# A change to a kernel

A Trainium2 kernel in Tile. Each change is traced through the code before it is run; then its result is given, and at the end why.

## The inputs

From the reference program:

~~~python
D_MODEL = 2048
BATCH = 1
SEQ = 256
DEPTH = 1
MEM_LEN = 256
D_FF = 5632
CONV_CH = 1536
CONV_WIDTH = 31
MLA_HEADS = 12
Q_LORA = 512
KV_LORA = 512
QK_NOPE = 128
QK_ROPE = 64
QK_DIM = QK_NOPE + QK_ROPE
V_HEAD = 128
MEM_HEADS = 4
MEM_HEAD_DIM = 256
N_BRANCH = 3
ROPE_THETA = 10000.0
EPS = 1e-6
Q_BLOCK = 128
IN_SIZES = (2 * CONV_CH, Q_LORA, KV_LORA, QK_ROPE, MEM_HEADS * MEM_HEAD_DIM, N_BRANCH * D_MODEL)
IN_COLS = 2 * CONV_CH + Q_LORA + KV_LORA + QK_ROPE + MEM_HEADS * MEM_HEAD_DIM + N_BRANCH * D_MODEL
kernel_name = "hybrid_gated_conformer_mla_memory_layer"
_first_inputs = setup_inputs
~~~

The reference program's inputs, by name, type and shape:

~~~text
x: float32 [1, 256, 2048]
mem: float32 [1, 256, 2048]
positions: int32 [1, 256]
g_ffn1: float32 [1, 2048]
w_ffn1_gu: float32 [1, 2048, 11264]
w_ffn1_down: float32 [1, 5632, 2048]
g_mix: float32 [1, 2048]
w_in: float32 [1, 2048, 11328]
b_gate: float32 [1, 6144]
conv_w: float32 [1, 31, 1536]
conv_b: float32 [1, 1536]
conv_ln_g: float32 [1, 1536]
conv_ln_b: float32 [1, 1536]
w_conv_out: float32 [1, 1536, 2048]
g_q_a: float32 [1, 512]
w_uq: float32 [1, 512, 2304]
g_kv_a: float32 [1, 512]
w_ukv: float32 [1, 512, 3072]
g_qnorm: float32 [1, 192]
g_knorm: float32 [1, 192]
w_mla_out: float32 [1, 1536, 2048]
g_mem: float32 [1, 2048]
w_mem_kv: float32 [1, 2048, 2048]
g_mqnorm: float32 [1, 256]
g_mknorm: float32 [1, 256]
w_mem_out: float32 [1, 1024, 2048]
w_out: float32 [1, 2048, 2048]
g_ffn2: float32 [1, 2048]
w_ffn2_gu: float32 [1, 2048, 11264]
w_ffn2_down: float32 [1, 5632, 2048]
~~~

## The kernel

This version passes the check below. Parts that the changes do not touch are left out, as marked.

~~~python
import heapq
import math
from contextlib import ExitStack
import numpy as np
import concourse.bass as bass
import concourse.tile as tile
from concourse import mybir
from concourse._compat import with_exitstack
from concourse.masks import make_identity
F32 = mybir.dt.float32
F32R = mybir.dt.float32r
I32 = mybir.dt.int32
AF = mybir.ActivationFunctionType
ALU = mybir.AluOpType
AX = mybir.AxisListType
P = 128
D = 2048
S = 256
D_FF = 5632
CONV_CH = 1536
CONV_W = 31
HEADS = 12
QK_NOPE = 128
QK_ROPE = 64
QK_DIM = 192
MEM_HEADS = 4
MEM_HD = 256
LORA = 512
EPS = 1e-6
ROPE_THETA = 10000.0
CB = 512
NCB = D // CB
PAD = CONV_W - 1
IN_CONV = 0
IN_CQ = 2 * CONV_CH
IN_CKV = IN_CQ + LORA
IN_KPE = IN_CKV + LORA
IN_MQ = IN_KPE + QK_ROPE
IN_GATE = IN_MQ + MEM_HEADS * MEM_HD
MASKED = -1.0e30
MAGIC = float(1.5 * 2.0 ** 23)
NB_RAW = 4
NB_H = 5
NB_L = 5
NB_GEN = 32
def split_const(value, widths):
    parts, rest = [], value
    for w in widths:
        e = math.floor(math.log2(abs(rest)))
        q = 2.0 ** (e - w + 1)
        part = math.floor(rest / q) * q
        parts.append(float(part))
        rest -= part
    parts.append(float(np.float32(rest)))
    return parts
def inv_freqs():
    return (ROPE_THETA ** (-np.arange(0, QK_ROPE, 2) / QK_ROPE)).astype(np.float32)
class Layer:
    def __init__(self, ctx, tc, d, out):
        self.tc, self.nc, self.d, self.out = tc, tc.nc, d, out
        pool = lambda **kw: ctx.enter_context(tc.tile_pool(**kw))
        self.cst = pool(name="cst", bufs=1)
        self.wp = pool(name="wp", bufs=1)
        self.gp = pool(name="gp", bufs=NB_GEN)
        self.sp = pool(name="sp", bufs=2)
        self.dp = pool(name="dp", bufs=1, space=bass.MemoryType.DRAM)
        self.accp = pool(name="accp", bufs=4, space=bass.MemoryType.PSUM)
        self.mp = pool(name="mp", bufs=4, space=bass.MemoryType.PSUM)
        self.n = 0
        self.clock = 0.0
        self.due = []
        self.pin = True
    def nm(self, s):
        self.n += 1
        return f"{s}_{self.n}"
    def gen(self, shape, dt=F32, name="g"):
        return self.gp.tile([P] + list(shape), dt, tag="gen", name=self.nm(name))
    def const(self, shape, dt=F32, name="c"):
        n = self.nm(name)
        return self.cst.tile(shape, dt, tag=n, name=n)
    def small(self, shape, name="st"):
        return self.sp.tile([P] + list(shape), F32, tag="small", bufs=24, name=self.nm(name))
    def acc(self):
        return self.accp.tile([P, CB], F32, tag="acc", name=self.nm("acc"))
    def misc(self):
        return self.mp.tile([P, CB], F32, tag="misc", name=self.nm("misc"))
    def junk(self):
        return self.sp.tile([P, CB], F32, tag="junk", bufs=2, name=self.nm("junk"))
    def defer(self, chunks, fn):
        self.n += 1
        heapq.heappush(self.due, (self.clock + chunks, self.n, fn))
    def tick(self, chunks):
        self.clock += chunks
        while self.due and self.due[0][0] <= self.clock:
            heapq.heappop(self.due)[2]()
    def until(self, ready):
        while not ready():
            heapq.heappop(self.due)[2]()
    def flush(self):
        self.until(lambda: not self.due)
    def pinned(self, ins, pin=False):
        return self.tc.keep_in_program_order(ins) if pin or self.pin else ins
    def chunk(self, W, k0, kk, c0, N):
        nc = self.nc
        raw = self.wp.tile([P, kk, N], F32, tag="raw", bufs=NB_RAW, name=self.nm("raw"))
        nc.sync.dma_start(out=raw, in_=W[k0 * P:(k0 + kk) * P, c0:c0 + N].rearrange("(k p) c -> p k c", p=P))
        wh = self.wp.tile([P, kk, N], F32R, tag="wh", bufs=NB_H, name=self.nm("wh"))
        self.pinned(nc.scalar.copy(wh, raw))
        wl = self.wp.tile([P, kk, N], F32R, tag="wl", bufs=NB_L, name=self.nm("wl"))
        self.pinned(nc.vector.tensor_tensor(out=wl, in0=raw, in1=wh.bitcast(F32), op=ALU.subtract))
        return wh, wl
    def linear(self, W, c0, N, xT, nk, before=None):
        nc = self.nc
        ps = [self.acc()[:, :N] for _ in range(2)]
        step = max(2, 1024 // N)
        k0s = list(range(0, nk, step))
        if before is not None:
            k0s.insert(1, 1)
        for k0, k1 in zip(k0s, k0s[1:] + [nk]):
            if before is not None:
                before(k0)
            kk = k1 - k0
            wh, wl = self.chunk(W, k0, kk, c0, N)
            for j in range(kk):
                kt = k0 + j
                xh, xl = xT(kt)
                st, sp = kt == 0, kt == nk - 1
                for tt in range(2):
                    t = slice(tt * P, tt * P + P)
                    nc.tensor.matmul(ps[tt], xh[:, t], wh[:, j, :], start=st, stop=False)
                    nc.tensor.matmul(ps[tt], xl[:, t], wh[:, j, :], start=False, stop=False)
                    nc.tensor.matmul(ps[tt], xh[:, t], wl[:, j, :], start=False, stop=sp)
            self.tick(kk * N / 1024.0)
        return ps
    def rsqrt_mean(self, ss, n, dim, out=None):
        gp = self.nc.gpsimd
        v = self.small([n], "v")
        gp.tensor_scalar(out=v, in0=ss, scalar1=1.0 / dim, scalar2=EPS, op0=ALU.mult, op1=ALU.add)
        r = self.small([n], "r") if out is None else out
        gp.tensor_tensor(out=r, in0=v, in1=self.mhalf[:, :n], op=ALU.pow)
        return r
    def sumsq(self, acc_ap, src, scale=1.0, pin=False):
        j = self.junk()
        shp = src.shape
        n = 1
        for s in shp[1:]:
            n *= s
        self.pinned(self.nc.scalar.activation(out=j[:, :n], in_=src, func=AF.Square, scale=scale,
                                              accum_out=acc_ap), pin)
    def split_from(self, h, l, src, scale=None):
        nc = self.nc
        if scale is None:
            nc.scalar.copy(h, src)
            nc.vector.tensor_tensor(out=l, in0=src, in1=h.bitcast(F32), op=ALU.subtract)
        else:
            nc.scalar.activation(out=h, in_=src, func=AF.Identity, scale=scale)
            nc.vector.scalar_tensor_tensor(out=l, in0=src, scalar=scale, in1=h.bitcast(F32),
                                           op0=ALU.mult, op1=ALU.subtract)
    def block_T(self, src, gain, delay=0.0, step=0.0):
        nc = self.nc
        t = {"left": 2}
        def piece(j0):
            if j0 == 0:
                t["h"] = self.gen([4, S], F32R, "tH")
                t["l"] = self.gen([4, S], F32R, "tL")
            h, l = t["h"], t["l"]
            ps = self.misc().rearrange("p (j t) -> p j t", j=2)
            for j in range(2):
                for tt in range(2):
                    nc.tensor.transpose(ps[:, j, tt * P:(tt + 1) * P],
                                        src[:, tt, (j0 + j) * P:(j0 + j + 1) * P], self.ident)
            g0 = gain(j0)
            if g0 is None or isinstance(g0, float):
                self.split_from(h[:, j0:j0 + 2, :], l[:, j0:j0 + 2, :], ps, g0)
            else:
                for j in range(2):
                    self.split_from(h[:, j0 + j, :], l[:, j0 + j, :], ps[:, j, :], gain(j0 + j))
            t["left"] -= 1
        for i in range(2):
            if delay + i * step > 0:
                self.defer(delay + i * step, lambda i=i: piece(2 * i))
            else:
                piece(2 * i)
        return t
    def xT_fn(self, blocks):
        def get(kt):
            t = blocks[kt // 4]
            self.until(lambda: t["left"] < 2 - kt % 4 // 2)
            return t["h"][:, kt % 4, :], t["l"][:, kt % 4, :]
        return get
    def stats(self, xs, dim, delay, step=1.0, pin=False, t=None):
        t = {} if t is None else t
        ss = self.small([2, len(xs)], "ss")
        def one(c):
            for tt in range(2):
                self.sumsq(ss[:, tt, c:c + 1], xs[c][:, tt], pin=pin)
        def last():
            t["r"] = self.finish_stats(ss, dim)
        for c in range(len(xs)):
            self.defer(delay + step * c, lambda c=c: one(c))
        self.defer(delay + step * len(xs), last)
        return t
    def get(self, t, key="r"):
        self.until(lambda: key in t)
        return t[key]
    def setup(self):
        nc, d = self.nc, self.d
        self.ident = self.const([P, P], name="ident")
        make_identity(nc, self.ident)
        self.mhalf = self.const([P, 16], name="mhalf")
        nc.gpsimd.memset(self.mhalf, -0.5)
    def load_gains(self, rows, name, eng):
        nc = self.nc
        total = sum(r.shape[0] // P for r in rows)
        st = self.junk()
        o, spans = 0, []
        for r in rows:
            n = r.shape[0] // P
            eng.dma_start(out=st[o:o + n, :P], in_=r.rearrange("(n p) -> n p", p=P))
            spans.append((o, n))
            o += n
        ps = self.misc()
        self.pinned(nc.tensor.transpose(ps[:, :total], st[:total, :P], self.ident[:total, :total]), name == "gains")
        cols = self.const([P, total], name=name)
        nc.scalar.copy(cols, ps[:, :total])
        return [cols[:, a:a + n] for a, n in spans]
    def setup_mixer(self):
        nc, d = self.nc, self.d
        (self.g_mix, self.g_ffn2, self.g_mem, self.ln_g, self.ln_b, self.cv_b, self.g_q_a, self.g_kv_a,
         gqn, gkn, gmq, gmk) = self.load_gains(
            [d["g_mix"], d["g_ffn2"], d["g_mem"], d["conv_ln_g"], d["conv_ln_b"], d["conv_b"], d["g_q_a"],
             d["g_kv_a"], d["g_qnorm"][0:P], d["g_knorm"][0:P], d["g_mqnorm"], d["g_mknorm"]], "gains", nc.gpsimd)
        self.g_nope = self.const([P, 1], name="g_nope")
        nc.vector.tensor_tensor(out=self.g_nope, in0=gqn, in1=gkn, op=ALU.mult)
        self.g_mm = self.const([P, 2], name="g_mm")
        nc.vector.tensor_tensor(out=self.g_mm, in0=gmq, in1=gmk, op=ALU.mult)
        self.cw = self.const([P, 12, CONV_W], name="cw")
        for b in range(3):
            st = self.junk()
            nc.gpsimd.dma_start(out=st[:CONV_W, :], in_=d["conv_w"][:, b * CB:(b + 1) * CB])
            ps = self.misc()
            for j in range(4):
                self.pinned(nc.tensor.transpose(ps[:, j * CONV_W:(j + 1) * CONV_W], st[:CONV_W, j * P:(j + 1) * P],
                                                self.ident[:CONV_W, :CONV_W]), True)
            nc.vector.tensor_copy(self.cw[:, 4 * b:4 * b + 4, :].rearrange("p a b -> p (a b)"),
                                  ps[:, :4 * CONV_W])
        self.mask = self.const([P, S], name="mask")
        nc.gpsimd.memset(self.mask, 0.0)
        nc.gpsimd.affine_select(out=self.mask, in_=self.mask, compare_op=ALU.is_ge, fill=MASKED, base=P,
                                pattern=[[-1, S]], channel_multiplier=1)
        self.ones = self.const([P, P], name="ones")
        nc.gpsimd.memset(self.ones, 1.0)
        self.eps = self.const([P, 1], name="eps")
        nc.gpsimd.memset(self.eps, EPS)
        self.rope_tables()
    def rope_tables(self):
# ... lines 257 to 267 left out
        W = self.gen([16, 2, H2], F32, "rope")
# ... lines 269 to 272 left out
        TWO_PI = 2.0 * math.pi
        BIG = 4096.0 * TWO_PI
        def nearest(out, src, per):
            v.tensor_scalar(out=fl(out), in0=fl(src), scalar1=1.0 / per, scalar2=MAGIC, op0=ALU.mult, op1=ALU.add)
            v.tensor_scalar(out=fl(out), in0=fl(out), scalar1=MAGIC, scalar2=None, op0=ALU.subtract)
        def sub(acc, n, c):
            v.scalar_tensor_tensor(out=fl(acc), in0=fl(n), scalar=-c, in1=fl(acc), op0=ALU.mult, op1=ALU.add)
        p = split_const(BIG, [7, 7, 7, 7])
# ... lines 281 to 296 left out
        LIM = 3.1415925
        v.tensor_scalar(out=fl(a), in0=fl(a), scalar1=LIM, scalar2=-LIM, op0=ALU.min, op1=ALU.max)
        sn, cs, hs = W[:, 5], W[:, 6], W[:, 7]
        nc.scalar.activation(out=fl(sn), in_=fl(a), func=AF.Sin)
        nc.scalar.activation(out=fl(hs), in_=fl(a), func=AF.Sin, scale=0.5)
        v.tensor_tensor(out=fl(cs), in0=fl(hs), in1=fl(hs), op=ALU.mult)
        v.tensor_scalar(out=fl(cs), in0=fl(cs), scalar1=-2.0, scalar2=1.0, op0=ALU.mult, op1=ALU.add)
        self.rope = {}
        for nmq in ("g_qnorm", "g_knorm"):
            g = self.const([P, QK_ROPE], name="gr")
            nc.gpsimd.dma_start(out=g, in_=d[nmq][P:QK_DIM].partition_broadcast(P))
            C = self.const([P, 2, QK_ROPE], name="ropeC")
            Sn = self.const([P, 2, QK_ROPE], name="ropeS")
            for half in range(2):
                hs_ = slice(half * H2, (half + 1) * H2)
                ho_ = slice((1 - half) * H2, (2 - half) * H2)
                v.tensor_tensor(out=C[:, :, hs_], in0=cs, in1=g[:, hs_].unsqueeze(1).to_broadcast([P, 2, H2]),
                                op=ALU.mult)
                v.tensor_tensor(out=Sn[:, :, hs_], in0=sn, in1=g[:, ho_].unsqueeze(1).to_broadcast([P, 2, H2]),
                                op=ALU.mult)
            v.tensor_scalar(out=Sn[:, :, 0:H2], in0=Sn[:, :, 0:H2], scalar1=-1.0, scalar2=None, op0=ALU.mult)
            self.rope[nmq] = (C, Sn)
    def gate_up(self, W, xT, rstd_, before=None, between=None):
        nc = self.nc
        hT = []
        for b in range(D_FF // CB):
            pg = self.linear(W, b * CB, CB, xT, D // P, before if b == 0 else None)
            rstd = self.get(rstd_)
            if b == 1 and between is not None:
                between()
            sg = self.gen([2, CB], F32, "sg")
            for tt in range(2):
                nc.scalar.activation(out=sg[:, tt], in_=pg[tt], func=AF.Silu, scale=rstd[:, tt:tt + 1])
            pu = self.linear(W, D_FF + b * CB, CB, xT, D // P)
            h = self.gen([2, CB], F32, "h")
            for tt in range(2):
                nc.vector.scalar_tensor_tensor(out=h[:, tt], in0=pu[tt], scalar=rstd[:, tt:tt + 1], in1=sg[:, tt],
                                               op0=ALU.mult, op1=ALU.mult)
            hT.append(self.block_T(h, lambda j: None, 1.5, 1.0))
        return hT
    def finish_stats(self, ss, dim):
        s2 = self.small([2], "s2")
        self.nc.vector.tensor_reduce(out=s2, in_=ss, axis=AX.X, op=ALU.add)
        return self.rsqrt_mean(s2, 2, dim)
    def gains(self, name, c):
        g = getattr(self, name)
        return lambda j: g[:, 4 * c + j:4 * c + j + 1]
    def run(self):
        nc, d = self.nc, self.d
        self.setup()
        x_v = d["x"].rearrange("(t p) c -> p t c", p=P)
        out_v = self.out.rearrange("(t p) c -> p t c", p=P)
        xs, blocks = [], []
        rstd = {}
        def load_x(k0):
            if k0 == 0:
                (self.g_ffn1,) = self.load_gains([d["g_ffn1"]], "g1", nc.scalar)
            c = k0 // 2
            if c < NCB and k0 % 2 == 0:
                x = self.gen([2, CB], F32, "x")
                n = CB // 2 if c == 0 else CB
                for o in range(0, CB, n):
                    nc.sync.dma_start(out=x[:, :, o:o + n], in_=x_v[:, :, c * CB + o:c * CB + o + n])
                xs.append(x)
            if k0 in (0, 2, 6, 10):
                c = (k0 + 2) // 4
                blocks.append(self.block_T(xs[c], self.gains("g_ffn1", c), 0.0, 0.1))
            self.pin = k0 < 2
            if k0 == 14:
                self.stats(xs, D, 0.1, 0.1, True, rstd)
        hT = self.gate_up(d["w_ffn1_gu"], self.xT_fn(blocks), rstd, load_x, self.setup_mixer)
        xd = [self.dp.tile([P, 2, CB], F32, tag=f"xd{c}", name=f"xd{c}") for c in range(NCB)]
        blocks = []
        for c in range(NCB):
            ps = self.linear(d["w_ffn1_down"], c * CB, CB, self.xT_fn(hT), D_FF // P)
            for tt in range(2):
                nc.vector.scalar_tensor_tensor(out=xs[c][:, tt], in0=ps[tt], scalar=0.5, in1=xs[c][:, tt],
                                               op0=ALU.mult, op1=ALU.add)
            nc.gpsimd.dma_start(out=xd[c], in_=xs[c])
            blocks.append(self.block_T(xs[c], self.gains("g_mix", c), 1.0, 1.0))
        rstd = self.stats(xs, D, 2.5, 1.0)
        merged = self.mixer(self.xT_fn(blocks), rstd)
        mT = merged
        xs, blocks = [], []
        for c in range(NCB):
            x = self.gen([2, CB], F32, "x1")
            nc.gpsimd.dma_start(out=x, in_=xd[c])
            xs.append(x)
        for c in range(NCB):
            ps = self.linear(d["w_out"], c * CB, CB, self.xT_fn(mT), D // P)
            for tt in range(2):
                nc.vector.tensor_tensor(out=xs[c][:, tt], in0=ps[tt], in1=xs[c][:, tt], op=ALU.add)
            blocks.append(self.block_T(xs[c], self.gains("g_ffn2", c), 1.0, 1.0))
        rstd = self.stats(xs, D, 2.5, 1.0)
        hT = self.gate_up(d["w_ffn2_gu"], self.xT_fn(blocks), rstd)
        for c in range(NCB):
            ps = self.linear(d["w_ffn2_down"], c * CB, CB, self.xT_fn(hT), D_FF // P)
            for tt in range(2):
                nc.vector.scalar_tensor_tensor(out=xs[c][:, tt], in0=ps[tt], scalar=0.5, in1=xs[c][:, tt],
                                               op0=ALU.mult, op1=ALU.add)
                nc.scalar.dma_start(out=out_v[:, tt, c * CB:(c + 1) * CB], in_=xs[c][:, tt])
    def mixer(self, xT, rstd_):
        nc, d = self.nc, self.d
        W = d["w_in"]
        KT = D // P
        aT = [self.gen([3, PAD + S], F32, "aT") for _ in range(4)]
        ys = [self.gen([4, S], F32, "y") for _ in range(3)]
        for a in aT:
            nc.gpsimd.memset(a[:, :, 0:PAD], 0.0)
        for b in range(3):
            p2 = self.linear(W, CONV_CH + b * CB, CB, xT, KT)
            if b == 0:
                r0 = self.get(rstd_)
                self.rmix = rstd = self.const([P, 2], name="rmix")
                nc.vector.tensor_copy(rstd, r0)
            sg = self.gen([2, CB], F32, "csg")
            for tt in range(2):
                nc.scalar.activation(out=sg[:, tt], in_=p2[tt], func=AF.Sigmoid, scale=rstd[:, tt:tt + 1])
            p1 = self.linear(W, b * CB, CB, xT, KT)
            a = self.gen([2, CB], F32, "ca")
            for tt in range(2):
                nc.vector.scalar_tensor_tensor(out=a[:, tt], in0=p1[tt], scalar=rstd[:, tt:tt + 1], in1=sg[:, tt],
                                               op0=ALU.mult, op1=ALU.mult)
            def piece(j0, a, b):
                ps = self.misc().rearrange("p (j t) -> p j t", j=2)
                for j in range(2):
                    for tt in range(2):
                        nc.tensor.transpose(ps[:, j, tt * P:(tt + 1) * P],
                                            a[:, tt, (j0 + j) * P:(j0 + j + 1) * P], self.ident)
                for j in range(2):
                    ch = 4 * b + j0 + j
                    dst = aT[ch // 3][:, ch % 3, :]
                    nc.scalar.copy(dst[:, PAD:], ps[:, j])
                    nc.scalar.activation(out=ys[ch // 4][:, ch % 4], in_=dst[:, 0:S], func=AF.Identity,
                                         scale=self.cw[:, ch, 0:1], bias=self.cv_b[:, ch:ch + 1])
            for i in range(2):
# ... lines 433 to 439 left out
        sskp = self.const([P, 2, 1], name="sskp")
        def q_head(h, src):
            i, hh = h // 2, h % 2
            sl = slice(hh * MEM_HD, (hh + 1) * MEM_HD)
            for tt in range(2):
                nc.scalar.activation(out=mq[i][:, tt, sl], in_=src[tt], func=AF.Identity, scale=rstd[:, tt:tt + 1])
            self.defer(1.0 + 1.5 * h, lambda: self.head_sumsq(ssq, mq, h))
        ps = self.linear(W, IN_KPE, QK_ROPE + MEM_HD, xT, KT)
        for tt in range(2):
# ... lines 449 to 452 left out
        ps = self.linear(W, IN_MQ + MEM_HD, 2 * MEM_HD, xT, KT)
        q_head(1, [p[:, 0:MEM_HD] for p in ps])
        q_head(2, [p[:, MEM_HD:] for p in ps])
        ps = self.linear(W, IN_MQ + 3 * MEM_HD, MEM_HD, xT, KT)
# ... lines 457 to 482 left out
        def gate(i, c):
            gates[i, c] = self.gate_block(W, xT, i, c)
# ... lines 485 to 495 left out
        fill += [[lambda c=c: gate(1, c)] for c in range(NCB)]
        for pr in range(HEADS // 2):
            self.mla_pair(pr, cqT, ckvT, krot, sskp, oT)
            for f in fill[pr]:
                f()
        yT = self.conv(aT, ys)
        def add(c, ps, g):
            for tt in range(2):
                t = self.sp.tile([P, CB], F32, tag="junk", bufs=2, name=self.nm("madd"))
                nc.vector.scalar_tensor_tensor(out=t, in0=g[:, tt], scalar=1.0, in1=ps[tt],
                                               op0=ALU.add, op1=ALU.mult)
                nc.vector.tensor_tensor(out=merged[c][:, tt], in0=t, in1=merged[c][:, tt], op=ALU.add)
        for c in range(NCB):
            gate(0, c)
        self.flush()
        for c in range(NCB):
            ps = self.linear(d["w_conv_out"], c * CB, CB, self.xT_fn(yT), 12)
            add(c, ps, gates.pop((0, c)))
        mT = []
        for c in range(NCB):
            ps = self.linear(d["w_mla_out"], c * CB, CB, self.xT_fn(oT), 12)
            add(c, ps, gates.pop((1, c)))
            mT.append(self.block_T(merged[c], lambda j: 0.5, 1.0, 1.0))
        return mT
    def gate_block(self, W, xT, i, c):
        nc = self.nc
        off = i * D + c * CB
        ps = self.linear(W, IN_GATE + off, CB, xT, D // P)
        bias = self.sp.tile([P, CB], F32, tag="bg", bufs=2, name=self.nm("bg"))
        nc.gpsimd.dma_start(out=bias, in_=self.d["b_gate"][off:off + CB].partition_broadcast(P))
        g = self.gen([2, CB], F32, "gate")
        for tt in range(2):
            nc.vector.scalar_tensor_tensor(out=g[:, tt], in0=ps[tt], scalar=self.rmix[:, tt:tt + 1], in1=bias,
                                           op0=ALU.mult, op1=ALU.add)
            nc.scalar.activation(out=g[:, tt], in_=g[:, tt], func=AF.Tanh, scale=0.5)
        return g
    def latent(self, W, c0, xT, KT, gain):
        nc = self.nc
        ps = self.linear(W, c0, CB, xT, KT)
        c = self.gen([2, CB], F32, "lat")
        for tt in range(2):
            nc.scalar.activation(out=c[:, tt], in_=ps[tt], func=AF.Identity, scale=self.rmix[:, tt:tt + 1])
        t = self.block_T(c, lambda j: gain[:, j:j + 1], 1.0, 1.0)
        rr = self.const([P, 2], name="rlat")
        def norm():
            ss = self.small([2], "ssl")
            for tt in range(2):
                self.sumsq(ss[:, tt:tt + 1], c[:, tt])
            self.rsqrt_mean(ss, 2, LORA, rr)
        self.defer(3.0, norm)
        return t, rr
    def conv(self, aT, ys):
        nc = self.nc
        for k in range(1, CONV_W):
            for ch in range(12):
                y = ys[ch // 4][:, ch % 4]
                nc.vector.scalar_tensor_tensor(out=y, in0=aT[ch // 3][:, ch % 3, k:k + S],
                                               scalar=self.cw[:, ch, k:k + 1], in1=y, op0=ALU.mult, op1=ALU.add)
        def channel_mean(tiles):
            t = self.gen([4, S], F32, "lns")
            nc.vector.tensor_tensor(out=t, in0=tiles[0], in1=tiles[1], op=ALU.add)
            nc.vector.tensor_tensor(out=t, in0=t, in1=tiles[2], op=ALU.add)
            nc.vector.tensor_tensor(out=t[:, 0:2], in0=t[:, 0:2], in1=t[:, 2:4], op=ALU.add)
            nc.vector.tensor_tensor(out=t[:, 0], in0=t[:, 0], in1=t[:, 1], op=ALU.add)
            ps = self.misc()
            nc.tensor.matmul(ps[:, :S], self.ones, t[:, 0], start=True, stop=True)
            return ps[:, :S]
        m = self.gen([4, S], F32, "lnm")
        yT = []
        def centre():
            nc.scalar.activation(out=m[:, 0], in_=channel_mean(ys), func=AF.Identity, scale=1.0 / CONV_CH)
            for y in ys:
                nc.vector.tensor_tensor(out=y, in0=y, in1=m[:, 0:1].to_broadcast([P, 4, S]), op=ALU.subtract)
            self.sq = [self.gen([4, S], F32, "lnq") for _ in range(3)]
            for y, q in zip(ys, self.sq):
                nc.scalar.activation(out=q, in_=y, func=AF.Square)
        def scale():
            nc.scalar.activation(out=m[:, 1], in_=channel_mean(self.sq), func=AF.Sqrt, scale=1.0 / CONV_CH,
                                 bias=self.eps)
            nc.vector.reciprocal(m[:, 2], m[:, 1])
        def third(b):
            y = ys[b]
            nc.vector.tensor_tensor(out=y, in0=y, in1=m[:, 2:3].to_broadcast([P, 4, S]), op=ALU.mult)
            for j in range(4):
                ch = 4 * b + j
                nc.scalar.activation(out=y[:, j], in_=y[:, j], func=AF.Silu, scale=self.ln_g[:, ch:ch + 1],
                                     bias=self.ln_b[:, ch:ch + 1])
            h = self.gen([4, S], F32R, "yH")
            l = self.gen([4, S], F32R, "yL")
            self.split_from(h, l, y)
            yT.append({"h": h, "l": l, "left": 0})
        self.defer(8.0, centre)
        self.defer(14.0, scale)
        for b in range(3):
            self.defer(17.0 + 3 * b, lambda b=b: third(b))
        return yT
    def memory_T(self):
        nc, d = self.nc, self.d
        mem_v = d["mem"].rearrange("(t p) c -> p t c", p=P)
        blocks, ms = [], []
        for c in range(NCB):
            m = self.gen([2, CB], F32, "mem")
            nc.gpsimd.dma_start(out=m, in_=mem_v[:, :, c * CB:(c + 1) * CB])
            ms.append(m)
            blocks.append(self.block_T(m, self.gains("g_mem", c), 6.0 + 5 * c, 2.5))
        return blocks, self.stats(ms, D, 6.0, 5.0)
    def head_sumsq(self, ss, tiles, h):
        i, hh = h // 2, h % 2
        for tt in range(2):
            self.sumsq(ss[:, i, tt, hh:hh + 1], tiles[i][:, tt, hh * MEM_HD:(hh + 1) * MEM_HD])
    def mem_attention(self, mq, mk, mv, ssq, ssk):
        nc = self.nc
        sq = self.const([P, 2, 2, 2], name="msq")
        nsq = self.const([P, 2, 2, 2], name="mnsq")
        rk = self.const([P, 2, 2, 2], name="mrk")
        scale = MEM_HD ** -0.5
        fl = lambda a: a.rearrange("p a b c -> p (a b c)")
        self.rsqrt_mean(fl(ssk), 8, MEM_HD, fl(rk))
# ... lines 614 to 618 left out
        def keys(h):
            i, hh = h // 2, h % 2
            hd = slice(hh * MEM_HD, (hh + 1) * MEM_HD)
            for tt in range(2):
                nc.vector.tensor_scalar(out=mk[i][:, tt, hd], in0=mk[i][:, tt, hd], scalar1=rk[:, i, tt, hh:hh + 1],
                                        scalar2=None, op0=ALU.mult)
        def turn(h, t):
            i, hh = h // 2, h % 2
            qk = t["qk"] = self.gen([2, 2, S], F32, "mqk")
            for w, src in ((0, mq[i]), (1, mk[i])):
                ps = self.misc().rearrange("p (j t) -> p j t", j=2)
                for dc in range(2):
                    for tt in range(2):
                        o = hh * MEM_HD + dc * P
                        nc.tensor.transpose(ps[:, dc, tt * P:(tt + 1) * P], src[:, tt, o:o + P], self.ident)
                if w == 0:
                    for dc in range(2):
                        nc.scalar.activation(out=qk[:, 0, dc], in_=ps[:, dc], func=AF.Identity,
                                             scale=self.g_mm[:, dc:dc + 1])
                else:
                    nc.vector.tensor_copy(qk[:, 1], ps)
# ... lines 640 to 683 left out
    def mla_pair(self, pr, cqT, ckvT, krot, sskp, oT):
# ... lines 685 to 694 left out
        for tt in range(2):
# ... lines 696 to 700 left out
            tmp = self.sp.tile([P, 2, QK_ROPE], F32, tag="rt", bufs=2, name=self.nm("rt"))
# ... lines 702 to 707 left out
        sq = self.small([2, 2], "sq")
        nsq = self.small([2, 2], "nsq")
        gp = nc.gpsimd
        for tt in range(2):
# ... lines 712 to 718 left out
        for tt in range(2):
            for h in range(2):
                self.sumsq(ssk[:, tt, h:h + 1], k4[tt][:, h, 0], scale=rck[:, tt:tt + 1])
        for tt in range(2):
# ... lines 723 to 725 left out
        for tt in range(2):
            gp.tensor_scalar(out=rkn[:, tt], in0=rk[:, tt], scalar1=rck[:, tt:tt + 1], scalar2=None, op0=ALU.mult)
        for tt in range(2):
# ... lines 729 to 734 left out
        T = {}
        def turn():
            qkT = T["qk"] = self.gen([2, 2, S], F32, "qkT")
            roT = T["ro"] = self.sp.tile([P, 2, S], F32, tag="roT", bufs=2, name=self.nm("roT"))
            for w in range(2):
                ps = self.misc().rearrange("p (h t) -> p h t", h=2)
                for h in range(2):
                    for tt in range(2):
                        nc.tensor.transpose(ps[:, h, tt * P:(tt + 1) * P], qk[:, tt, w, h], self.ident)
                if w == 0:
                    nc.scalar.activation(out=qkT[:, 0], in_=ps, func=AF.Identity, scale=self.g_nope)
                else:
                    v.tensor_copy(qkT[:, 1], ps)
            ps = self.misc().rearrange("p (w t) -> p w t", w=2)
            for w in range(2):
                for tt in range(2):
                    nc.tensor.transpose(ps[:, w, tt * P:(tt + 1) * P], rv[:, tt, 0, w], self.ident)
            nc.scalar.copy(roT, ps)
# ... lines 753 to 777 left out
        def probs(h):
            e = T["e", h]
            ps = self.misc()
            for j in range(3):
                nc.tensor.transpose(ps[:, j * P:(j + 1) * P], e[:, j * P:(j + 1) * P], self.ident)
            nc.scalar.copy(e[:, 2 * S:2 * S + 3 * P], ps[:, 0:3 * P])
# ... lines 784 to 795 left out
@with_exitstack
def tile_hybrid_layer(ctx: ExitStack, tc: tile.TileContext, *aps):
    d = {n: a for n, a in zip(_INS, aps)}
    Layer(ctx, tc, {n: a[0] for n, a in d.items()}, aps[len(_INS)][0]).run()
_INS = ["x", "mem", "positions", "g_ffn1", "w_ffn1_gu", "w_ffn1_down", "g_mix", "w_in", "b_gate", "conv_w",
# ... lines 801 to 803 left out
_OUTS = [((1, S, D), "float32")]
def kernel(**inputs):
# ... lines 806 to 809 left out
    for name in _INS:
        a = np.ascontiguousarray(inputs[name])
        arrays[f"in_{name}_dram"] = a
        args.append(nc.dram_tensor(f"in_{name}_dram", a.shape, mybir.dt.from_np(a.dtype), kind="ExternalInput").ap())
    for i, (shape, dtype) in enumerate(_OUTS):
        dt = mybir.dt.from_np(np.dtype(dtype))
        args.append(nc.dram_tensor(f"out_{i}_dram", shape, dt, kind="ExternalOutput").ap())
# ... lines 817 to 821 left out
~~~

## The check

Each version is built for the chip and then run in the instruction-level simulator with its race detector on. The run must end, and the outputs must be finite and agree with the reference within bounds. A version can fail by a data race, a semaphore race, a deadlock, NaN or inf, wrong values, a read of memory that it has not written, or a refusal by the build. The simulator fills memory that was never written with NaN and refuses most reads of bytes that still belong to an earlier tile. Tile gives a tile its slot at its first write; tiles of one tag take their slots in the order in which the code first writes them, while other ready work may be reordered; a deadlock over slots is found when the kernel is built. The race detector takes semaphore waits and drains, with what follows from them, as order. Queue order serves between TensorE's matmuls and transposes, except in the row-tile case below; on another engine it does not order a compute instruction's write after an earlier compute instruction's read, whatever the distance. It also counts as data races, when nothing orders them, two engines on one PSUM bank and 32-partition quadrant, reads included; two matmuls from different row tiles of one tiling mode into one bank and quadrant; and two Pool instructions in which different Q7 cores both read or both write the same 16 partitions, the cores being counted from each operand's start partition. A wait on an engine's compute instruction covers its earlier compute instructions. Most reads of SBUF or PSUM bytes last written under another tensor's name are refused, padding included.

## Change 1, to the kernel above

~~~diff
--- before.py
+++ after.py
@@ -39,10 +39,12 @@
 IN_GATE = IN_MQ + MEM_HEADS * MEM_HD
 MASKED = -1.0e30
 MAGIC = float(1.5 * 2.0 ** 23)
-NB_RAW = 4
-NB_H = 5
-NB_L = 5
-NB_GEN = 32
+NB_GEN = 25
+PAIRS = D // (2 * P)
+STRASSEN = (0, 1, 2)
+FFN_SLOTS = [("raw", 3, 8192), ("h", 6, 4096), ("l", 6, 4096), ("t", 1, 6144), ("h4", 2, 2048), ("l4", 2, 2048)]
+MIX_SLOTS = [("raw", 4, 4096), ("g0", 2, 4096), ("wh", 5, 4096), ("g1", 1, 4096), ("wl", 5, 4096), ("g2", 1, 4096),
+             ("g3", 3, 4096), ("bg", 2, 2048)]
 def split_const(value, widths):
     parts, rest = [], value
     for w in widths:
@@ -60,16 +62,32 @@
         self.tc, self.nc, self.d, self.out = tc, tc.nc, d, out
         pool = lambda **kw: ctx.enter_context(tc.tile_pool(**kw))
         self.cst = pool(name="cst", bufs=1)
-        self.wp = pool(name="wp", bufs=1)
         self.gp = pool(name="gp", bufs=NB_GEN)
         self.sp = pool(name="sp", bufs=2)
         self.dp = pool(name="dp", bufs=1, space=bass.MemoryType.DRAM)
         self.accp = pool(name="accp", bufs=4, space=bass.MemoryType.PSUM)
         self.mp = pool(name="mp", bufs=4, space=bass.MemoryType.PSUM)
         self.n = 0
+        self.slots = None
         self.clock = 0.0
         self.due = []
         self.pin = True
+    def stage(self, slots):
+        if self.slots is not None:
+            self.slots.close()
+        self.slots = ExitStack()
+        self.wp = {}
+        for tag, bufs, size in slots:
+            pool = self.slots.enter_context(self.tc.tile_pool(name=self.nm(tag), bufs=bufs))
+            self.wp[tag] = (pool, bufs, size)
+        self.spare = [t for t, bufs, _ in slots for _ in range(bufs) if t[0] == "g"]
+    def slot(self, tag, shape, dt, name=None):
+        pool, bufs, size = self.wp[tag]
+        return pool.tile([P] + list(shape), dt, tag=tag, bufs=bufs, name=self.nm(name or tag))
+    def gen2(self, shape, dt=F32, name="g"):
+        tag = self.spare.pop(0)
+        self.spare.append(tag)
+        return self.slot(tag, shape, dt, name)
     def nm(self, s):
         self.n += 1
         return f"{s}_{self.n}"
@@ -102,11 +120,11 @@
         return self.tc.keep_in_program_order(ins) if pin or self.pin else ins
     def chunk(self, W, k0, kk, c0, N):
         nc = self.nc
-        raw = self.wp.tile([P, kk, N], F32, tag="raw", bufs=NB_RAW, name=self.nm("raw"))
+        raw = self.slot("raw", [kk, N], F32)
         nc.sync.dma_start(out=raw, in_=W[k0 * P:(k0 + kk) * P, c0:c0 + N].rearrange("(k p) c -> p k c", p=P))
-        wh = self.wp.tile([P, kk, N], F32R, tag="wh", bufs=NB_H, name=self.nm("wh"))
+        wh = self.slot("wh", [kk, N], F32R)
         self.pinned(nc.scalar.copy(wh, raw))
-        wl = self.wp.tile([P, kk, N], F32R, tag="wl", bufs=NB_L, name=self.nm("wl"))
+        wl = self.slot("wl", [kk, N], F32R)
         self.pinned(nc.vector.tensor_tensor(out=wl, in0=raw, in1=wh.bitcast(F32), op=ALU.subtract))
         return wh, wl
     def linear(self, W, c0, N, xT, nk, before=None):
@@ -316,24 +334,222 @@
                                 op=ALU.mult)
             v.tensor_scalar(out=Sn[:, :, 0:H2], in0=Sn[:, :, 0:H2], scalar1=-1.0, scalar2=None, op0=ALU.mult)
             self.rope[nmq] = (C, Sn)
-    def gate_up(self, W, xT, rstd_, before=None, between=None):
-        nc = self.nc
+    def pair_chunk(self, W3, pr, b, seven, first=False):
+        nc = self.nc
+        ka = slice(2 * pr * P, (2 * pr + 1) * P)
+        kb = slice((2 * pr + 1) * P, (2 * pr + 2) * P)
+        cs = slice(b * CB, (b + 1) * CB)
+        raw = self.slot("raw", [4, CB], F32)
+        def split(src, tags, n):
+            h = self.slot(tags[0], [n, CB], F32R)
+            self.pinned(nc.scalar.copy(h, src))
+            l = self.slot(tags[1], [n, CB], F32R)
+            self.pinned(nc.vector.tensor_tensor(out=l, in0=src, in1=h.bitcast(F32), op=ALU.subtract))
+            return [(h[:, i], l[:, i]) for i in range(n)]
+        if not seven:
+            if first:
+                for i, k in enumerate((ka, kb)):
+                    for g in range(2):
+                        nc.sync.dma_start(out=raw[:, 2 * i + g], in_=W3[k, g, cs])
+            else:
+                for i, k in enumerate((ka, kb)):
+                    nc.sync.dma_start(out=raw[:, 2 * i:2 * i + 2], in_=W3[k, :, cs])
+            return split(raw[:, 0:2], "hl", 2) + split(raw[:, 2:4], "hl", 2)
+        nc.sync.dma_start(out=raw[:, 0:2], in_=W3[ka, :, cs])
+        nc.sync.dma_start(out=raw[:, 2], in_=W3[kb, 1, cs])
+        nc.sync.dma_start(out=raw[:, 3], in_=W3[kb, 0, cs])
+        t = self.slot("t", [3, CB], F32)
+        add = lambda o, x, y: self.pinned(nc.vector.tensor_tensor(out=o, in0=x, in1=y, op=ALU.add))
+        add(t[:, 0:2], raw[:, 0:2], raw[:, 1:3])
+        add(raw[:, 1], t[:, 0], raw[:, 2])
+        add(t[:, 2], raw[:, 1], raw[:, 3])
+        b11, t2 = split(raw[:, 0:2], "hl", 2)
+        t1, t3 = split(t[:, 0:2], "hl", 2)
+        b22, b21 = split(raw[:, 2:4], "hl", 2)
+        (t4,) = split(t[:, 2:3], ("h4", "l4"), 1)
+        return b11, t2, t1, t3, b21, t4, b22
+    def mul(self, ps, x, w, st, sp):
+        nc = self.nc
+        (xh, xl), (wh, wl) = x, w
+        nc.tensor.matmul(ps, xh, wh, start=st, stop=False)
+        nc.tensor.matmul(ps, xl, wh, start=False, stop=False)
+        nc.tensor.matmul(ps, xh, wl, start=False, stop=sp)
+    def pair_forms(self, xn, pr, g):
+        nc = self.nc
+        seven = pr in STRASSEN
+        ps = self.misc().rearrange("p (j t) -> p j t", j=4)
+        o = 2 * (pr % 2)
+        for j, (k, tt) in enumerate(((0, 0), (0, 1), (1, 1), (1, 0)) if seven else ((0, 0), (0, 1), (1, 0), (1, 1))):
+            nc.tensor.transpose(ps[:, j], xn[:, tt, (o + k) * P:(o + k + 1) * P], self.ident)
+        if not seven:
+            hl = self.gen([2, 2, 2, P], F32R, "xN")
+            for k in range(2):
+                self.split_from(hl[:, 0, k], hl[:, 1, k], ps[:, 2 * k:2 * k + 2], g[:, 2 * pr + k:2 * pr + k + 1])
+            return [[(hl[:, 0, k, tt], hl[:, 1, k, tt]) for tt in range(2)] for k in range(2)]
+        x = self.gen([7, P], F32, "xf")
+        for k in range(2):
+            nc.scalar.activation(out=x[:, 2 * k:2 * k + 2], in_=ps[:, 2 * k:2 * k + 2], func=AF.Identity,
+                                 scale=g[:, 2 * pr + k:2 * pr + k + 1])
+        v = nc.vector
+        v.tensor_tensor(out=x[:, 4:6], in0=x[:, 1:3], in1=x[:, 0:2], op=ALU.subtract)
+        v.tensor_tensor(out=x[:, 6], in0=x[:, 5], in1=x[:, 0], op=ALU.add)
+        v.tensor_tensor(out=x[:, 1], in0=x[:, 3], in1=x[:, 6], op=ALU.subtract)
+        h = self.gen([7, P], F32R, "xsH")
+        l = self.gen([7, P], F32R, "xsL")
+        self.split_from(h, l, x)
+        f = [(h[:, i], l[:, i]) for i in range(7)]
+        return dict(a11=f[0], s3=f[1], a22=f[2], a12=f[3], s7=f[4], s5=f[5], s6=f[6])
+    def group(self, W3, b, forms, order, mid=None):
+        nc = self.nc
+        F = [self.acc() for _ in range(4)]
+        begun = set()
+        n7 = sum(s for _, s in order)
+        left = {0: len(order), 1: len(order), 2: len(order), 3: len(order) - n7}
+        Q = []
+        def put(i, x, w, last):
+            self.mul(F[i], x, w, i not in begun, last)
+            begun.add(i)
+        def plain(pr, w, f):
+            for i in range(4):
+                left[i] -= 1
+            for k in range(2):
+                for g in range(2):
+                    for tt in range(2):
+                        i = 2 * g + tt
+                        put(i, f[k][tt], w[2 * k + g], k == 1 and left[i] == 0)
+        def first(w, f):
+            b11, t2, t1, t3, b21, t4, b22 = w
+            if not Q:
+                Q.extend(self.misc() for _ in range(4))
+                self.n7 = 0
+            st, sp = self.n7 == 0, self.n7 == n7 - 1
+            self.n7 += 1
+            for q, x, y in zip(Q, ("a11", "s6", "s5", "s7"), (b11, t2, t1, t3)):
+                self.mul(q, f[x], y, st, sp)
+        def second(w, f):
+            b11, t2, t1, t3, b21, t4, b22 = w
+            for i, x, y in ((0, "a12", b21), (1, "a22", t4), (2, "s3", b22)):
+                left[i] -= 1
+                put(i, f[x], y, left[i] == 0)
+        E = None
+        waiting = []
+        done = 0
+        for pos, (pr, seven) in enumerate(order):
+            f = forms(pr)
+            w = self.pair_chunk(W3, pr, b, seven, b == 0 and pos == 0)
+            if seven:
+                first(w, f)
+                done += 1
+                if pos == 0 and n7 > 1:
+                    waiting.append((w, f))
+                else:
+                    for a in waiting:
+                        second(*a)
+                    waiting = []
+                    second(w, f)
+            else:
+                plain(pr, w, f)
+            if n7 and done == n7 and E is None and not waiting:
+                E = self.remainders(Q)
+                Q = None
+            self.tick(4.0)
+            if mid is not None:
+                mid(pos)
+        return F, E
+    def remainders(self, Q):
+        nc, v = self.nc, self.nc.vector
+        p1, q6, p5, p7 = Q
+        E = self.slotE()
+        nc.scalar.copy(E[:, 0], p1)
+        v.tensor_tensor(out=E[:, 1], in0=q6, in1=E[:, 0], op=ALU.subtract)
+        v.tensor_tensor(out=E[:, 2], in0=E[:, 1], in1=p5, op=ALU.subtract)
+        v.scalar_tensor_tensor(out=E[:, 1], in0=E[:, 1], scalar=-1.0, in1=p7, op0=ALU.mult, op1=ALU.subtract)
+        v.tensor_tensor(out=E[:, 3], in0=E[:, 2], in1=p7, op=ALU.add)
+        return E
+    def slotE(self):
+        e = [self.gen([2, CB], F32, "E") for _ in range(2)]
+        class Both:
+            def __getitem__(_, key):
+                return e[key[1] // 2][:, key[1] % 2]
+        return Both()
+    def gate_up(self, W, blocks, xs, gain, rstd_, mid=None, between=None):
+        nc = self.nc
+        W3 = W.rearrange("k (g f) -> k g f", g=2)
+        get = self.xT_fn(blocks)
+        def plain_forms(pr):
+            r = []
+            for k in range(2):
+                h, l = get(2 * pr + k)
+                r.append([(h[:, tt * P:tt * P + P], l[:, tt * P:tt * P + P]) for tt in range(2)])
+            return r
+        forms = {}
+        def prepare(c):
+            rstd = self.get(rstd_)
+            xn = self.gen([2, CB], F32, "xn")
+            for tt in range(2):
+                nc.scalar.activation(out=xn[:, tt], in_=xs[c][:, tt], func=AF.Identity, scale=rstd[:, tt:tt + 1])
+            for pr in (2 * c, 2 * c + 1):
+                forms[pr] = self.pair_forms(xn, pr, gain)
+        def mid0(pos):
+            if mid is not None:
+                mid(pos)
+            if pos >= PAIRS - 4:
+                prepare(pos - (PAIRS - 4))
         hT = []
+        def turn(h):
+            t = self.gen([4, S], F32, "hT")
+            hT.append(t)
+            for j0 in (0, 2):
+                ps = self.misc().rearrange("p (j t) -> p j t", j=2)
+                for j in range(2):
+                    for tt in range(2):
+                        nc.tensor.transpose(ps[:, j, tt * P:(tt + 1) * P],
+                                            h[:, tt, (j0 + j) * P:(j0 + j + 1) * P], self.ident)
+                nc.scalar.copy(t[:, j0:j0 + 2], ps)
+        order0 = [(pr, False) for pr in range(PAIRS)]
+        rest = [pr for pr in range(PAIRS) if pr not in STRASSEN]
+        mixed = [(STRASSEN[0], True), (STRASSEN[1], True), (rest[0], False), (STRASSEN[2], True)]
+        mixed += [(pr, False) for pr in rest[1:]]
         for b in range(D_FF // CB):
-            pg = self.linear(W, b * CB, CB, xT, D // P, before if b == 0 else None)
-            rstd = self.get(rstd_)
-            if b == 1 and between is not None:
-                between()
+            if b == 0:
+                F, E = self.group(W3, b, plain_forms, order0, mid0)
+                if between is not None:
+                    between()
+                rstd = self.get(rstd_)
+                scale = lambda tt: rstd[:, tt:tt + 1]
+            else:
+                F, E = self.group(W3, b, forms.get, mixed)
             sg = self.gen([2, CB], F32, "sg")
-            for tt in range(2):
-                nc.scalar.activation(out=sg[:, tt], in_=pg[tt], func=AF.Silu, scale=rstd[:, tt:tt + 1])
-            pu = self.linear(W, D_FF + b * CB, CB, xT, D // P)
             h = self.gen([2, CB], F32, "h")
             for tt in range(2):
-                nc.vector.scalar_tensor_tensor(out=h[:, tt], in0=pu[tt], scalar=rstd[:, tt:tt + 1], in1=sg[:, tt],
-                                               op0=ALU.mult, op1=ALU.mult)
-            hT.append(self.block_T(h, lambda j: None, 1.5, 1.0))
+                if E is None:
+                    nc.scalar.activation(out=sg[:, tt], in_=F[tt], func=AF.Silu, scale=scale(tt))
+                else:
+                    nc.vector.tensor_tensor(out=sg[:, tt], in0=F[tt], in1=E[:, tt], op=ALU.add)
+                    nc.scalar.activation(out=sg[:, tt], in_=sg[:, tt], func=AF.Silu)
+            for tt in range(2):
+                if E is None:
+                    nc.vector.scalar_tensor_tensor(out=h[:, tt], in0=F[2 + tt], scalar=scale(tt), in1=sg[:, tt],
+                                                   op0=ALU.mult, op1=ALU.mult)
+                else:
+                    nc.vector.tensor_tensor(out=h[:, tt], in0=F[2 + tt], in1=E[:, 2 + tt], op=ALU.add)
+            if E is not None:
+                nc.vector.tensor_tensor(out=h, in0=h, in1=sg, op=ALU.mult)
+            self.defer(4.0 * 5 - 1 if b + 1 < D_FF // CB else 1.0, lambda h=h: turn(h))
         return hT
+    def h_fn(self, hT):
+        done = []
+        def get(kt):
+            while len(done) < min(len(hT), kt // 4 + 2):
+                i = len(done)
+                self.until(lambda: i < len(hT))
+                new = self.gen if i < 7 else self.gen2
+                h, l = new([4, S], F32R, "tH"), new([4, S], F32R, "tL")
+                self.split_from(h, l, hT[i])
+                done.append((h, l))
+            h, l = done[kt // 4]
+            return h[:, kt % 4, :], l[:, kt % 4, :]
+        return get
     def finish_stats(self, ss, dim):
         s2 = self.small([2], "s2")
         self.nc.vector.tensor_reduce(out=s2, in_=ss, axis=AX.X, op=ALU.add)
@@ -346,29 +562,42 @@
         self.setup()
         x_v = d["x"].rearrange("(t p) c -> p t c", p=P)
         out_v = self.out.rearrange("(t p) c -> p t c", p=P)
+        self.stage(FFN_SLOTS)
         xs, blocks = [], []
         rstd = {}
-        def load_x(k0):
-            if k0 == 0:
-                (self.g_ffn1,) = self.load_gains([d["g_ffn1"]], "g1", nc.scalar)
-            c = k0 // 2
-            if c < NCB and k0 % 2 == 0:
-                x = self.gen([2, CB], F32, "x")
-                n = CB // 2 if c == 0 else CB
-                for o in range(0, CB, n):
-                    nc.sync.dma_start(out=x[:, :, o:o + n], in_=x_v[:, :, c * CB + o:c * CB + o + n])
-                xs.append(x)
-            if k0 in (0, 2, 6, 10):
-                c = (k0 + 2) // 4
-                blocks.append(self.block_T(xs[c], self.gains("g_ffn1", c), 0.0, 0.1))
-            self.pin = k0 < 2
-            if k0 == 14:
+        def load_x(c):
+            x = self.gen([2, CB], F32, "x")
+            n = CB // 2 if c == 0 else CB
+            for o in range(0, CB, n):
+                nc.sync.dma_start(out=x[:, :, o:o + n], in_=x_v[:, :, c * CB + o:c * CB + o + n])
+            xs.append(x)
+        def turn_x(c):
+            blocks.append(self.block_T(xs[c], self.gains("g_ffn1", c), 0.0, 0.1))
+        def mid(pos):
+            self.pin = False
+            if pos < 3:
+                turn_x(pos + 1)
+            if pos == 1:
+                self.setup_mixer()
+            if pos == 2:
                 self.stats(xs, D, 0.1, 0.1, True, rstd)
-        hT = self.gate_up(d["w_ffn1_gu"], self.xT_fn(blocks), rstd, load_x, self.setup_mixer)
+        (self.g_ffn1,) = self.load_gains([d["g_ffn1"]], "g1", nc.scalar)
+        for c in range(NCB):
+            load_x(c)
+        turn_x(0)
+        hT = self.gate_up(d["w_ffn1_gu"], blocks, xs, self.g_ffn1, rstd, mid)
+        self.flush()
+        self.stage(MIX_SLOTS)
         xd = [self.dp.tile([P, 2, CB], F32, tag=f"xd{c}", name=f"xd{c}") for c in range(NCB)]
+        xd2 = [self.dp.tile([P, 2, CB], F32, tag=f"xe{c}", name=f"xe{c}") for c in range(NCB)]
         blocks = []
+        xs = []
+        hidden = self.h_fn(hT)
         for c in range(NCB):
-            ps = self.linear(d["w_ffn1_down"], c * CB, CB, self.xT_fn(hT), D_FF // P)
+            x = self.gen([2, CB], F32, "x")
+            nc.gpsimd.dma_start(out=x, in_=x_v[:, :, c * CB:(c + 1) * CB])
+            xs.append(x)
+            ps = self.linear(d["w_ffn1_down"], c * CB, CB, hidden, D_FF // P)
             for tt in range(2):
                 nc.vector.scalar_tensor_tensor(out=xs[c][:, tt], in0=ps[tt], scalar=0.5, in1=xs[c][:, tt],
                                                op0=ALU.mult, op1=ALU.add)
@@ -388,19 +617,28 @@
                 nc.vector.tensor_tensor(out=xs[c][:, tt], in0=ps[tt], in1=xs[c][:, tt], op=ALU.add)
             blocks.append(self.block_T(xs[c], self.gains("g_ffn2", c), 1.0, 1.0))
         rstd = self.stats(xs, D, 2.5, 1.0)
-        hT = self.gate_up(d["w_ffn2_gu"], self.xT_fn(blocks), rstd)
+        self.stage(FFN_SLOTS)
         for c in range(NCB):
-            ps = self.linear(d["w_ffn2_down"], c * CB, CB, self.xT_fn(hT), D_FF // P)
-            for tt in range(2):
-                nc.vector.scalar_tensor_tensor(out=xs[c][:, tt], in0=ps[tt], scalar=0.5, in1=xs[c][:, tt],
+            nc.gpsimd.dma_start(out=xd2[c], in_=xs[c])
+        hT = self.gate_up(d["w_ffn2_gu"], blocks, xs, self.g_ffn2, rstd)
+        self.flush()
+        self.stage(MIX_SLOTS)
+        hidden = self.h_fn(hT)
+        for c in range(NCB):
+            x = self.gen([2, CB], F32, "x2")
+            nc.gpsimd.dma_start(out=x, in_=xd2[c])
+            ps = self.linear(d["w_ffn2_down"], c * CB, CB, hidden, D_FF // P)
+            for tt in range(2):
+                nc.vector.scalar_tensor_tensor(out=x[:, tt], in0=ps[tt], scalar=0.5, in1=x[:, tt],
                                                op0=ALU.mult, op1=ALU.add)
-                nc.scalar.dma_start(out=out_v[:, tt, c * CB:(c + 1) * CB], in_=xs[c][:, tt])
+                nc.scalar.dma_start(out=out_v[:, tt, c * CB:(c + 1) * CB], in_=x[:, tt])
+        self.slots.close()
     def mixer(self, xT, rstd_):
         nc, d = self.nc, self.d
         W = d["w_in"]
         KT = D // P
-        aT = [self.gen([3, PAD + S], F32, "aT") for _ in range(4)]
-        ys = [self.gen([4, S], F32, "y") for _ in range(3)]
+        aT = [self.gen2([3, PAD + S], F32, "aT") for _ in range(4)]
+        ys = [self.gen2([4, S], F32, "y") for _ in range(3)]
         for a in aT:
             nc.gpsimd.memset(a[:, :, 0:PAD], 0.0)
         for b in range(3):
@@ -521,7 +759,7 @@
         nc = self.nc
         off = i * D + c * CB
         ps = self.linear(W, IN_GATE + off, CB, xT, D // P)
-        bias = self.sp.tile([P, CB], F32, tag="bg", bufs=2, name=self.nm("bg"))
+        bias = self.slot("bg", [CB], F32)
         nc.gpsimd.dma_start(out=bias, in_=self.d["b_gate"][off:off + CB].partition_broadcast(P))
         g = self.gen([2, CB], F32, "gate")
         for tt in range(2):
~~~

### Trace

1. The hunks, in order.
 - Constants: the generic tag drops from 32 to 25 slots; `FFN_SLOTS`, `MIX_SLOTS` and `STRASSEN` appear.
 - `__init__`, `stage`, `slot`, `gen2`: the single `wp` pool becomes one pool per tag, opened and closed by stage. `gen2` hands out tags whose name begins with "g", in rotation.
 - `chunk`: `raw`, `wh`, `wl` come from the stage pools.
 - `pair_chunk`, `mul`, `pair_forms`, `group`, `remainders`, `slotE`: a seven-product block scheme over 4 `acc` and 4 `misc` banks.
 - `gate_up`: new body; the hidden blocks are kept as one F32 tile each in `hT`.
 - `h_fn`: splits those into F32R high and low tiles, cached in `done`, on `gen` or `gen2`.
 - `run`: stages are switched, x is reloaded, and `xd2` in DRAM is added.
 - `mixer`, `gate_block`: `aT` and `ys` move to `gen2`, and the bias, tag `bg`, moves to a stage pool.

2. Space. Is it still enough? Before: 32·4096 for gen = 131072, raw/wh/wl 14·4096 = 57344, bg 4096; sum 192512. Now gen takes 25·4096 = 102400. MIX is 16384 + 8192 + 20480 + 4096 + 20480 + 4096 + 12288 + 4096 = 90112. The sum is 192512, unchanged. FFN is 24576 + 24576 + 24576 + 6144 + 4096 + 4096 = 88064, which is less. PSUM is unchanged at 4 + 4 banks. The generic tile's widest uses, `[2, 2, 2, P]` and `[4, S]`, are both 4096 bytes. Space closes.

3. Is the block algebra right? The transposes give x0 = a11, x1 = a21, x2 = a22, x3 = a12. `x[:, 4:6] = x[:, 1:3] - x[:, 0:2]` gives s7 = a21−a11 and s5 = a22−a21. x6 = a22−a21+a11, then x1 = a12−x6 = s3. For weights, t1 = b11+b12, t3 = b12+b22, t2 = b11+b12+b22, and t4 adds b21.
 - C11: a12·b21 + p1, correct.
 - C21: a22·t4 − q6 + p1 − p7. Expanded, −q6+p1−p7 = a21b11 − a22(b11+b12+b22), so the sum is a21b11 + a22b21, correct.
 - C12: s3·b22 + q6 − p1 − p5 = a12b22 + a11b12, correct.
 - C22: F[3] gets no seven-product term; E3 = E2 + p7 = a22b22 + a21b12, correct.
 `E[:, 2]` is computed before `E[:, 1]` is rewritten, so the sources are the intended ones.

4. Start and stop flags. n7 = 3 and the order has 8 entries, so `left` is 8, 8, 8, 5. Five plain pairs each lower every entry and three seven-pairs lower entries 0 to 2; all reach 0 at the last plain pair with k == 1. `begun` gives each bank exactly one start. The Q banks start at self.n7 == 0 and stop at 2. Each of the eight accumulations has its own bank, so the `first_mm` clearing of a whole bank, described by the Trainium skill's PSUM page, clears no other group.

5. Can a deferred transposition ask for a fifth `misc` bank while Q holds four? Q lives from pos 0 to pos 3. `turn` is deferred by 4·5−1 = 19. Group ticks are 4, 8, 12, 16, 20, so it fires after pos 4, behind `remainders` at pos 3. Group 0 has no Q, and its stats and block pieces are gone by pos 4, since `prepare` calls `self.get(rstd_)`. This closes.

6. Operands of `remainders` and the final sums: each VectorE instruction has at most one PSUM tensor (q6, p5, p7 or F[i]) and one SBUF tensor, which is legal. The PSUM reads follow the matmuls through Tile's dependencies.

7. Generic slots during `gate_up`. Forms: three seven-pairs at 2 tiles plus five plain at 1 = 11. At b = 10, pos 3: 11 + hT_0..8 (9) + h_9 + E (2) = 23. The turn adds hT_9 before h_9 goes: 24. At the end, hT 10 + E 2 + sg + h = 14, plus at most 11 forms = 25. This fits exactly in 25.

8. `h_fn` after FFN1. `D_FF // CB` = 11, and `self.flush()` has run, so `len(hT)` is 11. `hidden = self.h_fn(hT)` is made once, outside `for c in range(NCB)`, and `done` belongs to that closure. Every c reads the same tiles, so each of the 22 tiles lives until the matmuls of c = 3.
 The choice is `new = self.gen if i < 7 else self.gen2`. Blocks 0..6 take 14 generic tiles. Blocks 7, 8, 9, 10 take 8 tiles through `gen2`.

9. How many slots has `gen2`? `self.spare` over MIX_SLOTS is g0, g0, g1, g2, g3, g3, g3: "bg" fails `t[0] == "g"`. That is 7 slots, matching `aT` (4) and `ys` (3) of the mixer. By hand, with `stage` having just rebuilt the list:
 - i = 7: h on g0, l on g0, both slots of g0 taken.
 - i = 8: h on g1, l on g2.
 - i = 9: h on g3, l on g3.
 - i = 10: h on g3, and l on g0 again, a third tile on a tag with `bufs` 2.

10. Could the third g0 tile find a free slot? It is requested when `kt // 4 + 2` reaches 11, at kt = 36 of c = 0. Its write is the VectorE subtract in `split_from`. It needs block 7's h or l to be released. Those are read at kt = 28..31 of c = 0 and again, out of `done`, at kt = 28..31 of c = 1, 2 and 3. Release waits for all readers. The c = 3 matmuls come after c = 0's or c = 1's kt = 40..43 on TensorE: the `acc` tag has four banks and each linear takes two, so c = 2 needs the banks of c = 0 or c = 1, freed only when that group finishes and is evacuated. But kt = 40..43 of c = 0 and of c = 1 read block 10's l, the very tile without a slot. The wait is a cycle, with no scheduling freedom that avoids it.

11. Might the generic tag offer relief? It does not: `slot` binds the tile to `self.wp["g0"]`, with bufs 2. The generic tag at c = 3 holds 14 + xs 4 + mixer blocks 0..2 (6) = 24 of 25, so that side fits and is no cause. The FFN2 down projection builds `h_fn` in the same way and has the same shortage.

12. Remaining places. `xd2` is written by `nc.gpsimd.dma_start(out=xd2[c], in_=xs[c])` before it is read under the same name. `aT` and `ys` need exactly 7 `gen2` tiles. `bg` has 2048 bytes for `[CB]`. No earlier refusal appears in these lines.

13. Weighing: the algebra, flags, banks and space close. The only fault is the eighth long-lived `gen2` tile against seven slots, and it is certain on every schedule. The forecast is a slot deadlock found when the kernel is built, at the last hidden block of the first down projection.

Verdict before the run: it deadlocks (chance of passing: 4 in 100).

### Result

The version deadlocked.

~~~text
DeadlockException: Deadlock detected!
Tile bg_1879_9166 (needed by I-9167, InstDMACopy from kernel.py::763) is waiting for a slot of tag 'bg' of pool 'bg_871' (bufs=2); all of that tag's slots are held by bg_1793_8738, bg_1839_8961.
Tile aT_1197_5990 (needed by I-5997, InstMemset from kernel.py::643) is waiting for a slot of tag 'g1' of pool 'g1_867' (bufs=1); all of that tag's slots are held by tH_936_4566.
Tile aT_1199_5992 (needed by I-5999, InstMemset from kernel.py::643) is waiting for a slot of tag 'g3' of pool 'g3_870' (bufs=3); all of that tag's slots are held by tH_944_4606, tH_952_4646, tL_945_4607.
Tile aT_1198_5991 (needed by I-5998, InstMemset from kernel.py::643) is waiting for a slot of tag 'g2' of pool 'g2_869' (bufs=1); all of that tag's slots are held by tL_937_4567.
Tile tL_953_4647 (needed by I-4649, InstTensorTensor from kernel.py::172) is waiting for a slot of tag 'g0' of pool 'g0_865' (bufs=2); all of that tag's slots are held by tH_928_4526, tL_929_4527.
Tile wh_1050_5177 (needed by I-5178, InstTensorCopy from kernel.py::126) is waiting for a slot of tag 'wh' of pool 'wh_866' (bufs=5); all of that tag's slots are held by wh_1033_5105, wh_1036_5123, wh_1044_5148, wh_958_4682, wh_961_4700.
Tile acc_1041_5144 (needed by I-5152, InstMatmult from kernel.py::148) is waiting for a slot of tag 'acc' of pool 'accp' (bufs=4); all of that tag's slots are held by acc_873_4274, acc_874_4275, acc_966_4721, acc_967_4722.
Tile raw_1062_5256 (needed by I-5257, InstDMACopy from kernel.py::124) is waiting for a slot of tag 'raw' of pool 'raw_864' (bufs=4); all of that tag's slots are held by raw_1049_5175, raw_1053_5202, raw_1056_5220, raw_1059_5238.
If the tiles on a line above must be live at the same time, raise bufs= for their tag or give some of them another tag.
  line 1055, in kernel: with tile.TileContext(nc) as tc:
~~~

## Trying a fix

Steps 9 to 11 found it: `tL_953` waits for tag `g0` (bufs=2), held by `tH_928` and `tL_929`. Eight long-lived tiles meet seven `gen2` slots. One must move to `gen`, where step 11 leaves exactly one slot; both down projections share `h_fn`.

~~~diff
--- before.py
+++ after.py
@@ -544,6 +544,6 @@
                 i = len(done)
                 self.until(lambda: i < len(hT))
-                new = self.gen if i < 7 else self.gen2
-                h, l = new([4, S], F32R, "tH"), new([4, S], F32R, "tL")
+                h = (self.gen if i < 8 else self.gen2)([4, S], F32R, "tH")
+                l = (self.gen if i < 7 else self.gen2)([4, S], F32R, "tL")
                 self.split_from(h, l, hT[i])
                 done.append((h, l))
~~~

Hidden tiles become 15 generic and 7 on `gen2`, each staged slot used once, so the rotation ends where it began and `aT` and `ys` take the slots as they free. At c = 3 the generic tag holds 15 + 4 + 6 = 25 of 25. Bytes are unchanged. The main risk is a shortage later in the mixer, partly left out, where tiles can no longer use slots that `aT` frees; a pass remains more likely than not. Chance of passing: 68 in 100.

The patched version deadlocked.

~~~text
DeadlockException: Deadlock detected!
Tile bg_2573_12367 (needed by I-12368, InstDMACopy from kernel.py::763) is waiting for a slot of tag 'bg' of pool 'bg_871' (bufs=2); all of that tag's slots are held by bg_2509_12025, bg_2539_12187.
Tile lnq_2508_12021 (needed by I-12024, InstActivation from kernel.py::809) is waiting for a slot of tag 'gen' of pool 'gp' (bufs=25); all of that tag's slots are held by gate_2191_10408, gate_2284_10769, gate_2377_11130, gate_2470_11491, lnm_2471_11856, lnq_2506_12019, lnq_2507_12020, merged_1979_9577, merged_2003_9687, merged_2074_9939, merged_2098_10049, oH_1748_8531, oH_1750_8533, oH_1752_8535, oL_1749_8532, oL_1751_8534, oL_1753_8536, tH_1046_5164, tH_1121_5587, tH_1208_6020, tH_971_4741, tL_1047_5165, tL_1122_5588, tL_1209_6021, tL_972_4742.
[cut]
~~~

### A second try, on top of the first

The first fault is gone: the `g0` cycle no longer shows, and the one it hid does. The message, cut after two lines, has `lnq_2508` waiting for `gen` (bufs=25), held by 8 `tH`/`tL` of the mixer input, 4 `merged`, 4 gates, 6 `oH`/`oL`, `lnm_2471` and 2 `lnq`. `centre` fires on the last tick of `gate(0, 0)`, so the third `lnq` precedes that gate's tile. The `tH`/`tL` end with `gate(0, 3)`, whose `acc` banks need `gate(0, 1)` evacuated. Change 1 moved `aT` to `gen2`, so its four slots, free after the taps, no longer serve `gen`. The repair puts `m` and the three `lnq` there: fourteen earlier calls leave the rotation at g0, g0, g1, g2, exactly those of `aT`.

~~~diff
--- before.py
+++ after.py
@@ -799,5 +799,5 @@
             nc.tensor.matmul(ps[:, :S], self.ones, t[:, 0], start=True, stop=True)
             return ps[:, :S]
-        m = self.gen([4, S], F32, "lnm")
+        m = self.gen2([4, S], F32, "lnm")
         yT = []
         def centre():
@@ -805,5 +805,5 @@
             for y in ys:
                 nc.vector.tensor_tensor(out=y, in0=y, in1=m[:, 0:1].to_broadcast([P, 4, S]), op=ALU.subtract)
-            self.sq = [self.gen([4, S], F32, "lnq") for _ in range(3)]
+            self.sq = [self.gen2([4, S], F32, "lnq") for _ in range(3)]
             for y, q in zip(ys, self.sq):
                 nc.scalar.activation(out=q, in_=y, func=AF.Square)
~~~

Long-lived generic tiles are 22 before `gate(0, 0)`, and 24 with the first two gates. `yH` of block 0 is the 25th; `yL` waits for input blocks to end. That wait resolves: `gate(0, 3)` takes the banks of `gate(0, 1)`, already evacuated, and its matmuls free 8 tiles. The `gen2` tiles wait only for the taps, and no bytes are added. A further shortage or a value fault in the second feed-forward part remains possible, but a pass is likelier. Chance of passing: 77 in 100.

The patched version passed the check.

The run confirms both repairs for the check: it found no deadlock, race or wrong value, and the patched version was not run on a chip. The patch cures both slot shortages without undoing the staging or the seven-product scheme. The second try makes `centre` wait for nothing new, since it already needed the finished taps. Moving `m` was not tested apart from moving the three `lnq` tiles, so its need is not proven. The printed lines show no further place to mend.

## Why change 1 failed

The deciding rule comes from the check's account of Tile: tiles of one tag are first written in code order, and a new tile of a full tag waits for a release. If the release of every slot of that tag can come only after the waiting tile itself, or one queued behind it, has been written, none arrives.

The first fault breaks it within `h_fn`, as steps 8 to 10 lay out. The second breaks it in the convolution's normalisation, where the third `lnq` tile stands ahead of the tiles of the branch 0 gates, and the input blocks are released only after the first two of those gates are evacuated. Each cycle stands by itself, and the first stopped the build before the second could show.

Before the change one generic tag of 32 slots protected both places. `block_T` gave the hidden tiles slots there directly, with no rotation over small tags. `aT` and `ys` drew on the same tag, so the four slots of `aT` passed to the normalisation tiles once the taps had been computed. The change kept the bytes, but split the slots into 25 and 7, which cannot lend to each other.

On a chip. The build stops while the instructions are being ordered, so no program exists and nothing reaches a chip.

The trace in hindsight. The forecast was right about the result and about the place where it first showed. Steps 8 to 10 decided it, and they hold. Step 13 is contradicted in one point: the eighth `gen2` tile was not "The only fault". The first try removed that shortage, and the build then stopped at a second one in `conv`. Step 12 counted `gen2` for `aT` and `ys`, but the generic tag was not counted through the mixer, after `aT` had left it.

Recounted: 192512 bytes for the mixer stage before and after, 88064 for the FFN slots, and `left` of 8, 8, 8, 5. The mixer holds 22 long-lived generic tiles before `gate(0, 0)`: 8 of input, 4 `merged`, 4 gates and 6 of `oT`. The `merged` and `oT` tiles are counted from the second message, since the lines that make them are left out. With `m` and three `lnq` tiles that makes 26 against 25.

The algebra, flags and PSUM use of steps 3 to 6 could not be run in the failing version. The patched version leaves those lines alone, and it passed with them. The same shortage in the second down projection is mended by the one edit of `h_fn`.

To carry over. When a change splits one tag into several, count the live tiles of each tag at every later stage, not only where the new code stands, because slots that one group used to pass to another no longer do. Where tiles are cached across an outer loop and spread over tags in rotation, follow the rotation by hand to the last tile.
